# A change to a kernel

A Trainium2 kernel in raw Bass. Each change is traced through the code before it is run; then its result is given, and at the end why.

## The inputs

From the reference program:

~~~python
D_MODEL = 1024
BATCH = 1
SEQ = 512
DEPTH = 1
D_MIX = D_MODEL
HEAD_DIM = 64
RWKV_WIDTH = D_MIX // 2
SB_WIDTH = D_MIX - RWKV_WIDTH
RWKV_HEADS = RWKV_WIDTH // HEAD_DIM
SB_HEADS = SB_WIDTH // HEAD_DIM
DECAY_LORA = 64
ICLR_LORA = 64
SHIFT_COLS = 3 * RWKV_WIDTH + DECAY_LORA + ICLR_LORA
RWKV_COLS = SHIFT_COLS + RWKV_WIDTH
SB_COLS = 4 * SB_WIDTH
IN_COLS = RWKV_COLS + SB_COLS
Q_BLOCK = 128
NORM_EPS = 1e-6
GN_EPS = 64e-5
N_MIXERS = 4
CHUNK = 64
CONV_K = 5
PLE_DIM = 256
GDN_QK_HEADS = 8
GDN_V_HEADS = 16
GDN_HEAD_DIM = 128
GDN_KEY_WIDTH = GDN_QK_HEADS * GDN_HEAD_DIM
GDN_VAL_WIDTH = GDN_V_HEADS * GDN_HEAD_DIM
GDN_CONV_CH = 2 * GDN_KEY_WIDTH + GDN_VAL_WIDTH
GDN_IN = GDN_CONV_CH + GDN_VAL_WIDTH + 4 * GDN_V_HEADS
M2_D_INNER = 2 * D_MODEL
M2_HEAD_DIM = 64
M2_HEADS = M2_D_INNER // M2_HEAD_DIM
M2_GROUPS = 4
M2_HEADS_PER_GROUP = M2_HEADS // M2_GROUPS
M2_STATE = 128
M2_CONV_CH = M2_D_INNER + 2 * M2_GROUPS * M2_STATE
HG_EXPAND = 128
GLA_HEADS = 4
def setup_inputs(seed=0):
    out = dict(first_inputs(seed))
    for name, value in second_inputs(seed + 1).items():
        if name != "x":
            out[name + "_2"] = value
    return out
def setup_inputs(seed=0):
    import zlib
    import numpy as np
    out = dict(_drawn_inputs(seed))
    spreads = {}
    factors = {'decay_w2': 3.48,
     'k_k': 6.434,
     'k_a': 4.229,
     'rwkv_ln_w': 4.797,
     'rwkv_ln_b': 7.968,
     'sb_norm_g': 4.571,
     'gdn_norm_w_2': 5.218,
     'moe_b_group_2': 140.477,
     'moe_b_router_2': 18.805}
    for name, (base, spread) in spreads.items():
        noise = np.random.default_rng([zlib.crc32(name.encode()), seed]).standard_normal(out[name].shape)
        drawn = base * np.exp(spread * noise) if base else spread * noise
        out[name] = jnp.asarray(drawn.astype(out[name].dtype))
    for name, factor in factors.items():
        out[name] = (out[name] * factor).astype(out[name].dtype)
    return out
~~~

## The kernel

This version passes the check below. Parts that the changes do not touch are left out, as marked.

~~~python
from contextlib import ExitStack
import math
import numpy as np
import concourse.bass as bass
from concourse import mybir
F32 = mybir.dt.float32
BF16 = mybir.dt.bfloat16
U8 = mybir.dt.uint8
U32 = mybir.dt.uint32
I32 = mybir.dt.int32
ALU = mybir.AluOpType
ACT = mybir.ActivationFunctionType
X_AXIS = mybir.AxisListType.X
P = 128
SEQ, D = 512, 1024
NT = SEQ // P
ND = D // P
# ... lines 18 to 29 left out
NEXP, NGRP, EPG, HID = 32, 4, 8, 256
PLE = 256
# ... lines 32 to 40 left out
    def step(self, name=None):
        self.k += 1
        if name is not None:
            self.names[name] = self.k
        n, self.owed = 1 + self.owed, 0
        return self.sem, self.unit * n
# ... lines 47 to 57 left out
    def at(self, name, i=None):
        if "steps" in self.names or "per iteration" in self.names:
            return self.sem, self.value(self.names[name], i)
        return self.sem, self.value(self.names.get(name, 1), i)
    def last(self):
        return self.sem, self.value(self.k, self.i)
    def end(self, i=None):
        if i is None:
            return self.sem, self.unit * self.names.get("steps", 1)
        return self.sem, (i + 2) * (self.unit * (self.per or 1))
# ... lines 68 to 75 left out
def bcast(ap, n):
    return ap.unsqueeze(2).to_broadcast([ap.shape[0], ap.shape[1], n])
def repeat(ap, n):
    return ap.unsqueeze(1).to_broadcast([ap.shape[0], n, ap.shape[1]])
def build(nc, a, out, book):
# ... lines 81 to 91 left out
    ident = sb("ident", [P, P])
    ones = sb("ones", [P, P])
# ... lines 94 to 96 left out
    LT = sb("LT", [P, P])
# ... lines 98 to 106 left out
    arena = sb("arena", [P, 20480])
    mask_by, mask_of = sb("mask_by", [P, P], BF16), sb("mask_of", [P, P], BF16)
    ps = ctx.enter_context(nc.psum_tensor("ps", [P, 8, 512], F32))
    FIXED, FSLOTS = 4, P // 2
    FIXED_GROUPS = ((0, 32, 0), (32, 32, 0), (64, 32, 1), (96, 32, 1))
    GROUPS = ((0, 32, 0), (32, 32, 0), (64, 32, 0), (96, 32, 1))
    BIG = (NEXP - FIXED) // 2
    SMALL = NEXP - BIG
    MAXT = max((2 * SEQ + BIG * 95) // 96, (2 * SEQ * SMALL // NEXP + SMALL * 31) // 32)
    MAXIT = (MAXT + 1) // 2
    NTAB = 2 * MAXIT + 2
# ... lines 118 to 120 left out
    cut = [0]
    def take(*shape):
        n = math.prod(shape)
        ap = arena[:, cut[0]:cut[0] + n]
        cut[0] += n
        assert cut[0] <= arena.shape[1], cut[0]
        if len(shape) == 2:
            return ap.rearrange("p (a b) -> p a b", a=shape[0])
        if len(shape) == 3:
            return ap.rearrange("p (a b c) -> p a b c", a=shape[0], b=shape[1])
        if len(shape) == 4:
            return ap.rearrange("p (a b c d) -> p a b c d", a=shape[0], b=shape[1], c=shape[2])
        return ap
# ... lines 134 to 149 left out
    cut[0] = 7172
# ... lines 151 to 155 left out
    gate = sb("gate", [P, D])
# ... lines 157 to 173 left out
        for q, (c0, n) in enumerate(PIECES):
# ... lines 175 to 180 left out
        for name, at, n in PARAMS:
# ... lines 182 to 207 left out
        def link(ins, name=None):
            ins.then_inc(*su_pool.step(name))
            pool.wait_ge(*su_pool.last())
# ... lines 211 to 283 left out
        def link(ins, name=None):
            ins.then_inc(*su_dve.step(name))
            dve.wait_ge(*su_dve.last())
# ... lines 287 to 315 left out
        link(dve.scalar_tensor_tensor(out=gs, in0=modc[:, 8:16], scalar=1.0, in1=par[:, PAR_G:PAR_G + 8],
                                      op0=ALU.add, op1=ALU.mult), "scales")
# ... lines 318 to 325 left out
    cut[0] = 0
# ... lines 327 to 356 left out
    HALF = (slice(0, HD), slice(HD, P))
    QUARTER = [slice(r * QB, r * QB + QB) for r in range(4)]
    WID = [SEQ - j * P for j in range(NT)]
    OFF = (0, 512, 1024, 896)
# ... lines 361 to 408 left out
        for j, c0 in enumerate(wq_cols):
# ... lines 410 to 693 left out
        def link(ins, name=None):
            ins.then_inc(*S.step(name))
            act.wait_ge(*S.last())
        after(act, SETUP[:2])
        S = lo_act
# ... lines 699 to 714 left out
        S = rw_act
# ... lines 716 to 723 left out
            def weights(h):
                act.wait_ge(*rw_pe.at(f"sb R {h}", n))
                act.activation(wt[:, h, :], ZP[h], ACT.Exp).then_inc(*rw_act.step(f"sb weights {h}"))
# ... lines 727 to 817 left out
        def link(ins, name=None):
            ins.then_inc(*S.step(name))
            pool.wait_ge(*S.last())
        after(pool, SETUP)
        S = lo_pool
# ... lines 823 to 834 left out
        S = rw_pool
# ... lines 836 to 854 left out
        def link(ins, name=None):
            ins.then_inc(*S.step(name))
            dve.wait_ge(*S.last())
# ... lines 858 to 860 left out
        S = lo_dve
# ... lines 862 to 864 left out
        link(dve.scalar_tensor_tensor(out=lora, in0=lora, scalar=mu, in1=loraraw[:, 1:SEQ + 1], op0=ALU.mult, op1=ALU.add))
# ... lines 866 to 876 left out
        S = rw_dve
# ... lines 878 to 1000 left out
    cut[0] = 0
# ... lines 1002 to 1064 left out
        def link(ins, name=None):
            ins.then_inc(*o1_dve.step(name))
            dve.wait_ge(*o1_dve.last())
# ... lines 1068 to 1088 left out
    cut[0] = 0
# ... lines 1090 to 1130 left out
    gate_rows = nc.dram_tensor("gate_rows", (HD, SEQ), F32, kind="Internal").ap()
# ... lines 1132 to 1137 left out
    last = Stage(steps("last_head_products"), steps("last_head_vector"), steps("last_head_scalar"),
                 ago=Stage(loop.pe, loop.dve, loop.act, LOOPS - 1))
# ... lines 1140 to 1147 left out
    def across(m):
        for e in range(2):
            to, of = QUARTER[2 * e:2 * e + 2][::1 if m % 4 < 2 else -1]
# ... lines 1151 to 1156 left out
    def _(sp):
        sp.wait_ge(*o1_pe.at("y 3 1"))
        qkv_cols = ((0, 0, P), (P, D, P), (2 * P, 2 * D, 2 * P))
        for dst, c0, each in qkv_cols:
# ... lines 1161 to 1169 left out
        for d in range(2):
            rows = gate_rows.flatten().rearrange("(a n) -> a n", a=1)[:, 48 * d * SEQ:(48 * d + 2) * SEQ]
            sp.dma_start(XD[:, 2 * d:2 * d + 2, :].rearrange("p b t -> p (b t)"), rows.to_broadcast([P, 2 * SEQ])).then_inc(gr_in.sem, 16)
        sp.wait_ge(*first.pe.at("projected"))
        for dst, c0, each in qkv_cols:
# ... lines 1175 to 1177 left out
        def gate_sums_in(n):
            for d in range(2):
                at = slice((48 * d + 2 * n) * SEQ, (48 * d + 2 * n + 2) * SEQ) if isinstance(n, int) else bass.ds(n * 2 * SEQ + 48 * SEQ * d, 2 * SEQ)
                rows = gate_rows.flatten().rearrange("(a n) -> a n", a=1)[:, at]
# ... lines 1182 to 1200 left out
    def _(pe):
# ... lines 1202 to 1329 left out
        def levels(s, scan):
            for lv in range(1, LEVELS):
                top, joined = lv == LEVELS - 1, lv == LEVELS - 2
                for st in range(3):
                    if st < 2:
# ... lines 1335 to 1340 left out
                        if top:
                            for m in (0, 2, 1, 3, 4, 6, 5, 7):
                                to, of = HALF if m % 4 < 2 else HALF[::-1]
# ... lines 1344 to 1476 left out
        def link(ins, S, name=None):
            ins.then_inc(*S.step(name))
            act.wait_ge(*S.last())
        after(act, OUT1)
        S = ab_act
# ... lines 1482 to 1689 left out
    def _(dve):
        def link(ins, S, name=None):
            ins.then_inc(*S.step(name))
            dve.wait_ge(*S.last())
        after(dve, OUT1)
        S = ab_dve
# ... lines 1696 to 1713 left out
        def gate_sums():
            dve.wait_ge(*ab_pe.at("sums"))
            sums = ps[:, 1, 0:256].rearrange("p (t c) -> p t c", t=NT)
            link(dve.tensor_copy(pre[:, 3, :, :], sums[:, :, 0:32]), S)
            link(dve.tensor_copy(pre[:, 6, :, :], sums[:, :, 32:64]), S)
            link(dve.tensor_tensor(pre[:, 5, :, :], pre[:, 6, :, :], pre[:, 3, :, :], ALU.subtract), S, "sums")
# ... lines 1720 to 1725 left out
        def taps_of(s):
            if s.ago:
                dve.wait_ge(*s.dve.last())
            src = tapsof.rearrange("p n w j -> p n (w j)")[:, next_head(s, 1), :].rearrange("p a c -> p (a c)")
            link(dve.tensor_scalar(taps.rearrange("p w j -> p (w j)"), src, 1.0, None, ALU.mult), s.dve, "taps")
        def columns(s):
            two = next_head(s, 2)
            src = pre[:, 0:3, :, :].rearrange("p q t (d h) -> p (q t d) h", d=2)[:, :, two]
            link(dve.tensor_scalar(pcg[:, 0:3, :, :].rearrange("p q t (d e) -> p (q t d) e", d=2), src, 1.0, None, ALU.mult), s.dve, "columns")
        def scan_columns(s, scan):
            if scan:
                dve.wait_ge(*s.act.at(f"qS {NT - 1}", s.i))
            src = pre[:, 3:7, :, :].rearrange("p q t (d h) -> p (q t d) h", d=2)[:, :, next_head(s, 2)]
            dve.tensor_scalar(pcg[:, 3:7, :, :].rearrange("p q t (d e) -> p (q t d) e", d=2), src, 1.0, None, ALU.mult)\
               .then_inc(*s.dve.step("scan columns"))
        def convolve(s, j):
            raw = ps[:, 6 + PLACE[j] % 2, :]
            dve.wait_ge(*s.act.at(f"centre {j}", s.i))
            for w in (1, 3, 0, 4):
                off = w - TAPS // 2
                to = slice(max(0, -off), SEQ - max(0, off))
                of = slice(max(0, off), SEQ - max(0, -off))
# ... lines 1748 to 1980 left out
    cut[0] = 0
    sets = [take(6 * ND * HID), W[:].rearrange("p h n -> p (h n)")]
    lng, lnb = take(2, D), take(2, D)
# ... lines 1984 to 1987 left out
    rb = take(NGRP + NEXP)
    lg = take(NT, NGRP + NEXP)
    desc = take(EPG)
    ohg, gex, geq = take(NT, NGRP), take(NT, NGRP), take(NT, NGRP)
    prod = take(NT * NGRP, EPG)
    e8, e8b, eq8, oh1, oh2 = [take(NT, EPG) for _ in range(5)]
# ... lines 1994 to 2020 stand in the diff
    wpp = hTall[:, 0:2 * D].rearrange("p (k n) -> p k n", k=2)
    pT = hTall[:, 2 * D:3 * D].rearrange("p (k t) -> p k t", k=2)
    idxu = sb("idxu", [P, NTAB], U32)
    idxf = sb("idxf", [P, 2], U32)
    etab = sb("etab", [1, 2 * NTAB], I32)
    nit = sb("nit", [1, 1], I32)
# ... lines 2027 to 2029 left out
    yd = nc.dram_tensor("expert_rows", (2 * SEQ, D), F32, kind="Internal").ap()
    ring = [sets[1][:, 4096 * s:4096 * s + 4096].rearrange("p (k n) -> p k n", k=4) for s in range(3)]
    w_out2 = a["gdn_w_out_2"][0].rearrange("(k p) n -> p k n", p=P)
    o2_pe, o2_dve, o2_act, o2_pool = steps("out2_products"), steps("out2_vector"), steps("out2_scalar"), steps("out2_pool")
    o2_in = [sem(f"out2_weights_in{s}") for s in range(3)]
    ln_in, rt_in, x2_out, p_in = sem("layernorm_in"), sem("router_in"), sem("x2_rows_out"), sem("p_in")
    KW = ND * HID
    KINDS = ("gate", "up", "down")
    fixed_in = [[sem(f"fixed_{n}_in{b}") for b in range(2)] for n in KINDS]
# ... lines 2039 to 2046 stand in the diff
        t, h = bank // 2, bank % 2
        for k in range(lo, hi):
            pe.matmul(ps[:, bank, :], yT[:, k, t * P:(t + 1) * P], ring[0][:, k, 512 * h:512 * h + 512], start=(k == 0), stop=False)
    def layernorm(dve, act_steps, S, t, which, name, eps, halves):
        def link(ins, n=None):
            ins.then_inc(*S.step(n))
            dve.wait_ge(*S.last())
# ... lines 2054 to 2059 left out
        link(dve.scalar_tensor_tensor(out=xtok[:, t, :], in0=xtok[:, t, :], scalar=mv[:, t, 0:1], in1=lng[:, which, :],
                                      op0=ALU.subtract, op1=ALU.mult))
        dve.wait_ge(*act_steps.at(f"{name} rstd {t}"))
        link(dve.scalar_tensor_tensor(out=xtok[:, t, :], in0=xtok[:, t, :], scalar=lrs[:, t:t + 1], in1=lnb[:, which, :],
                                      op0=ALU.mult, op1=ALU.add), f"{name} {t}")
# ... lines 2065 to 2067 left out
        act.wait_ge(*S.last())
        act.activation(lrs[:, t:t + 1], lrs[:, t:t + 1], ACT.Exp, scale=-0.5).then_inc(*S.step(f"{name} rstd {t}"))
    @runs("sync")
# ... lines 2071 to 2077 stand in the diff
                sp.dma_start(x2d[k * SEQ + t * P:k * SEQ + (t + 1) * P, :], xtok[:, t, :]).then_inc(x2_out, 16)
        sp.wait_ge(*loop.pe.at("projected", LOOPS - 1))
        for c in range(4):
# ... lines 2081 to 2085 left out
            if c == 3:
                sp.wait_ge(*o2_pe.at("y 0"))
            sp.dma_start(ring[c % 3], w_out2[:, 4 * c:4 * c + 4, :]).then_inc(o2_in[c % 3], 16)
        for w in range(2):
            for dst, name in ((lng, "ln_g_2"), (lnb, "ln_b_2")):
                sp.dma_start(dst[:, w, :], flat(name)[:, w * D:(w + 1) * D].to_broadcast([P, D])).then_inc(ln_in, 16)
        for dst, name, c0, n in ((wr, "moe_w_group_2", 0, NGRP), (wr, "moe_w_router_2", NGRP, NEXP)):
# ... lines 2093 to 2100 stand in the diff
        sp.wait_ge(*o2_pe.at("y 2"))
        fixed_load(1, 2)
        for t in range(NT - 1):
            keep_rows(t)
        sp.wait_ge(*o2_pe.at(f"h {NT - 1}"))
# ... lines 2106 to 2112 stand in the diff
            pe.wait_ge(*o2_dve.at(f"x2 {t}"))
            for k in range(ND):
                mm = pe.transpose(ps[:, 2 * t + k // 4, P * (k % 4):P * (k % 4) + P], xtok[:, t, k * P:(k + 1) * P], ident[:])
            mm.then_inc(*o2_pe.step(f"x^T {t}"))
        def logits(t):
            pe.wait_ge(*o2_act.at(f"hT {t}"))
            for k in range(ND):
                mm = pe.matmul(ps[:, 0, NL * t:NL * t + NL], hT[:, k, t * P:(t + 1) * P], wr[:, k, :], start=(k == 0), stop=(k == ND - 1))
            return mm
        NL = NGRP + NEXP
        after(pe, GDN)
        for c in range(4):
            pe.wait_ge(o2_in[c % 3], 16 * (c // 3 + 1))
            for t in range(NT):
                if c == 3 and t == NT - 1:
                    turn_x2(0)
                for h in range(2):
# ... lines 2130 to 2135 left out
                    if c == 3:
                        mm.then_inc(*o2_pe.step(f"h {t}" if h else f"half {t}"))
            if c < 3:
                mm.then_inc(*o2_pe.step(f"y {c}"))
# ... lines 2140 to 2163 stand in the diff
            act.wait_ge(*o2_pe.at(f"x^T {t}"))
            act.activation(hT[:, :, t * P:(t + 1) * P], ps[:, 2 * t:2 * t + 2, :].rearrange("p b (k c) -> p (b k) c", k=4), ACT.Copy)\
               .then_inc(*o2_act.step(f"hT {t}"))
        after(act, GDN)
        rsqrt_of(act, o2_dve, o2_act, 0, "x2")
        rsqrt_of(act, o2_dve, o2_act, 1, "x2")
        keep_xT(0)
        rsqrt_of(act, o2_dve, o2_act, 2, "x2")
        keep_xT(1)
# ... lines 2173 to 2180 stand in the diff
        act.activation(dd, dd, ACT.Exp).then_inc(*o2_act.step("exp experts"))
        o2_act.close()
    @runs("gpsimd")
    def _(pool):
        after(pool, GDN)
        for j in range(EPG):
# ... lines 2187 to 2193 stand in the diff
        pool.wait_ge(*o2_pe.at(f"h {NT - 1}"))
        pool.memset(xg, 0.0).then_inc(*o2_pool.step("token rows zeroed"))
        o2_pool.close()
    ex = {e: steps(f"experts_{n}") for e, n in (("pe", "products"), ("dve", "vector"), ("act", "scalar"), ("pool", "pool"))}
    ex0 = {e: steps(f"fixed_tiles_{n}") for e, n in (("pe", "products"), ("dve", "vector"), ("act", "scalar"), ("pool", "pool"))}
    ex_w = [[steps(f"experts_{n}_in{b}", 16) for b in range(2)] for n in KINDS]
    ex_g = [sem(f"experts_tokens_in{b}") for b in range(2)]
    ex_y = [sem(f"experts_rows_out{b}") for b in range(2)]
# ... lines 2202 to 2205 left out
    def clamp(dve, b, i):
        S = of_tile("dve", i)
        dve.wait_ge(*of_tile("pe", i).at(f"gate {b}", i))
# ... lines 2209 to 2212 left out
        S = of_tile("dve", i)
# ... lines 2214 to 2219 left out
        S = of_tile("dve", i)
# ... lines 2221 to 2226 left out
    def _(dve):
        def link(ins, name=None):
            ins.then_inc(*o2_dve.step(name))
            dve.wait_ge(*o2_dve.last())
        def first_max(onehot, x, m, eq, n):
            link(dve.tensor_reduce(m, x, X_AXIS, ALU.max))
            link(dve.tensor_tensor(eq, x, bcast(m, n), ALU.is_equal))
            link(dve.tensor_tensor(eq, eq, repeat(desc[:, 0:n], NT), ALU.mult))
            link(dve.tensor_reduce(wa, eq, X_AXIS, ALU.max))
            link(dve.tensor_tensor(onehot, eq, bcast(wa, n), ALU.is_equal))
        after(dve, GDN)
        dve.wait_ge(ln_in, 64)
        for t in range(NT):
            def add_mixed(h):
                hs = slice(512 * h, 512 * h + 512)
                dve.wait_ge(*o2_pe.at(f"h {t}" if h else f"half {t}"))
                link(dve.scalar_tensor_tensor(out=xtok[:, t, hs], in0=xtok[:, t, hs], scalar=ALPHA, in1=ps[:, 2 * t + h, :],
                                              op0=ALU.mult, op1=ALU.add))
            layernorm(dve, o2_act, o2_dve, t, 0, "x2", LN_EPS, add_mixed)
        dve.wait_ge(*o2_pe.at("logits"))
        dve.wait_ge(rt_in, 64)
# ... lines 2248 to 2314 stand in the diff
        link(dve.tensor_tensor(picked, pick8, repeat(code, 2 * NT), ALU.mult))
        link(dve.tensor_reduce(st_, picked, X_AXIS, ALU.add))
        link(dve.tensor_scalar(ia, st_, 1024.0, None, ALU.is_ge))
# ... lines 2318 to 2326 stand in the diff
        link(dve.tensor_tensor(qk_, qk_, fac8, ALU.mult))
        link(dve.tensor_tensor(pk_, rd, qk_, ALU.subtract))
        link(dve.tensor_scalar(ia, ia, -96.0, 96.0, ALU.mult, ALU.add))
        link(dve.tensor_tensor(pk_, pk_, ia, ALU.add))
        link(dve.tensor_tensor(Ak, repeat(iota, 2 * NT), bcast(pk_, P), ALU.is_equal))
        link(dve.tensor_tensor(Bk, repeat(iota[:, 0:NTAB], 2 * NT), bcast(st_, NTAB), ALU.is_equal))
        link(dve.tensor_tensor(Bk, Bk, bcast(tok8, NTAB), ALU.mult), "rows")
# ... lines 2334 to 2336 left out
        dve.wait_ge(*ex0["pe"].at("indices"))
        link(dve.tensor_scalar(idxu[:], ps[:, 7, 0:NTAB], float(NOROW), None, ALU.add), "tokens")
        dve.wait_ge(*o2_act.at("exp groups"))
        link(dve.tensor_reduce(gsum4, gex, X_AXIS, ALU.add))
        dve.wait_ge(*o2_act.at("exp experts"))
# ... lines 2342 to 2351 left out
        n_it = iterations(dve)
        S = ex["dve"]
# ... lines 2354 to 2360 left out
    def iterations(eng):
        eng.wait_ge(*o2_dve.at("tables"))
# ... lines 2363 to 2366 left out
    def _(sp):
# ... lines 2368 to 2370 left out
        n_it = iterations(sp)
        for s in loads:
            s.credit(sp)
        with sp.Fori(0, n_it) as i:
            for s in loads:
                s.begin(i)
# ... lines 2377 to 2383 stand in the diff
            for s in loads:
# ... lines 2385 to 2402 stand in the diff
        S = ex0["pool"]
        pool.wait_ge(*o2_dve.at("fixed tokens"))
        pool.wait_ge(x2_out, 32 * NT)
        gather(0, idxf[:, 0:1], S, (fixed_g[0], 16))
        gather(1, idxf[:, 1:2], S, (fixed_g[1], 16))
        pool.wait_ge(*o2_dve.at("tokens"))
        pool.wait_ge(fixed_g[0], 16)
        pool.wait_ge(*ex0["pe"].at("first xg^T"))
        gather(0, idxu[:, 0:1], S, (ex_g[0], 16))
        pool.wait_ge(fixed_g[1], 16)
# ... lines 2413 to 2420 stand in the diff
        S.credit(pool)
        with pool.Fori(0, n_it) as i:
            S.begin(i)
            for b in range(2):
                pool.wait_ge(*ex["pe"].at(f"xg^T {b}", i if b else i - 1))
# ... lines 2426 to 2434 stand in the diff
        def turn(b):
# ... lines 2436 to 2445 stand in the diff
            for f in range(2):
                mm = pe.transpose(ps[:, 4, f * P:(f + 1) * P], gh[:, b, :].rearrange("p (c f) -> p f c", f=2)[:, f, :], ident[:])
            return mm
        def down(b, groups):
# ... lines 2450 to 2456 left out
        S = ex0["pe"]
        pe.wait_ge(fixed_g[0], 16)
        turn(0).then_inc(*S.step("first xg^T"))
        for b in range(2):
            o = 1 - b
# ... lines 2462 to 2468 stand in the diff
                    mm = pe.matmul(ps[:, 7, 0:NTAB], Ak[:, j, :], Bk[:, j, :], start=(j == 0), stop=(j == 2 * NT - 1))
                mm.then_inc(*S.step("indices"))
                pe.wait_ge(fixed_g[1], 16)
# ... lines 2472 to 2474 left out
            pe.wait_ge(*ex0["dve"].at(f"hidden {b}"))
            turn_hidden(b).then_inc(*S.step(f"h^T {b}"))
            pe.wait_ge(*ex0["act"].at(f"h^T {b}"))
            pe.wait_ge(fixed_in[2][b], 32)
            if b:
                pe.wait_ge(*ex0["dve"].at("y 0"))
            down(b, FIXED_GROUPS).then_inc(*S.step(f"down {b}"))
        S.close()
        o2_pe.close()
        n_it = iterations(pe)
        S = ex["pe"]
# ... lines 2486 to 2505 left out
    def _(act):
# ... lines 2507 to 2526 left out
        n_it = iterations(act)
        S = ex["act"]
# ... lines 2529 to 2533 left out
    yg = yTall.rearrange("p (t k d) -> p t k d", t=NT, k=2)
    co_in = [[sem(f"combine_in{t}_{k}") for k in range(2)] for t in range(NT)]
# ... lines 2536 to 2539 left out
    fin_pe, fin_dve, fin_act = steps("last_products"), steps("last_vector"), steps("last_scalar")
    co_pool = steps("combine_pool")
# ... lines 2542 to 2544 left out
    def _(pool):
        n_it = iterations(pool)
        for e in ("pe", "dve", "act"):
            pool.wait_ge(*ex[e].end(n_it - 1))
        for b in range(2):
            pool.wait_ge(ex_g[b], 16 * n_it + 16)
            pool.wait_ge(ex_y[b], 16 * n_it + 16)
        pool.tensor_tensor(spare2[:, 2:3], ones[:, 0:1], ones[:, 0:1], ALU.mult).then_inc(*co_pool.step("rows out"))
        co_pool.close()
# ... lines 2554 to 2565 stand in the diff
        sp.wait_ge(stores, 16 * len(PARTS))
# ... lines 2567 to 2575 stand in the diff
                for k in range(2):
                    mm = pe.matmul(ps[:, 2 * t + h, :], pT[:, k, t * P:(t + 1) * P], wpp[:, k, 512 * h:512 * h + 512], start=(k == 0),
                                   stop=(k == 1))
            mm.then_inc(*fin_pe.step(f"proj {t}"))
        def turn_x(t):
            pe.wait_ge(*fin_dve.at(f"x3 {t}"))
            pe.wait_ge(*fin_act.at(f"xT {t - 1}" if t else f"proj {NT - 1}"))
            for k in range(ND):
                mm = pe.transpose(ps[:, 6 + k // 4, P * (k % 4):P * (k % 4) + P], xtok[:, t, k * P:(k + 1) * P], ident[:])
            mm.then_inc(*fin_pe.step(f"x^T {t}"))
        turn_x(0)
        pe.wait_ge(fin_in, 16)
        for t in range(NT):
# ... lines 2589 to 2592 left out
            for h in range(2):
# ... lines 2594 to 2596 left out
                mm.then_inc(*fin_pe.step(f"gate {t}" if h else f"half {t}"))
                if h == 0 and t < NT - 1:
                    turn_x(t + 1)
        fin_pe.close()
    @runs("scalar")
    def _(act):
        def link(ins, name=None):
            ins.then_inc(*fin_act.step(name))
# ... lines 2605 to 2614 stand in the diff
               .then_inc(*fin_act.step(f"xT {t}"))
        def sigmoid_x(t, c0, n):
            act.wait_ge(*fin_dve.at(f"clamped {t} {c0}"))
# ... lines 2618 to 2626 left out
        for t, c0, n in PARTS:
# ... lines 2628 to 2632 left out
    def _(dve):
        def link(ins, name=None):
            ins.then_inc(*fin_dve.step(name))
            dve.wait_ge(*fin_dve.last())
# ... lines 2637 to 2648 left out
        n_it = iterations(dve)
# ... lines 2650 to 2684 left out
def compose(nc, names, shapes, dtypes):
    args = {n: nc.dram_tensor(f"in_{n}_dram", s, d, kind="ExternalInput").ap() for n, s, d in zip(names, shapes, dtypes)}
    return args, nc.dram_tensor("out_0_dram", (1, SEQ, D), F32, kind="ExternalOutput").ap()
# ... lines 2688 to 2707 left out
~~~

## The check

Each version is built for the chip and then run in the instruction-level simulator with its race detector on. The run must end, and the outputs must be finite and agree with the reference within bounds. A version can fail by a data race, a semaphore race, a deadlock, NaN or inf, wrong values, a read of memory that it has not written, or a refusal by the build. The simulator fills memory that was never written with NaN and refuses most reads of bytes that still belong to an earlier tile.

## Change 1, to the kernel above

~~~diff
--- before.py
+++ after.py
@@ -1994,27 +1994,25 @@
     gmax, gsum4, v1, v2, dd, wa, wb = [take(NT) for _ in range(7)]
     pick = take(2, NT, NEXP)
     both = take(NT, NEXP)
-    sums = take(NT + 1, NEXP)
     cnt, starts, held_by, key, pos, big, code = [take(NEXP) for _ in range(7)]
     iota = take(P)
     tok8 = take(2 * NT)
     rk, rd, lim, st_, qk_, pk_, ia, fac8, r3, neg = [take(2 * NT) for _ in range(10)]
-    etf = take(2 * NTAB)
-    tmp1 = take(MAXIT)
+    nf = take(1)
     cm, tiles2, ends2, starts2 = [take(2, NEXP) for _ in range(4)]
     picked = take(2 * NT, NEXP)
     rows_b = take(2 * NT, FIXED)
-    shared_at = cut[0]
+    pkf, rkf = take(2 * NT, FIXED), take(2 * NT)
+    cmpd, keyc = take(NEXP), take(1)
+    cmpt, etf, pidx = take(2, NEXP), take(2), take(1)
     gh = take(2, HID)
     hgT = take(2, 2, P)
-    ptok = arena[:, shared_at:shared_at + NT * PLE].rearrange("p (t c) -> p t c", t=NT)
+    ptok = lng[:, 0, :].rearrange("p (t c) -> p t c", t=NT)
     yTall = yT[:].rearrange("p k t -> p (k t)")
     hTall = hT[:].rearrange("p k t -> p (k t)")
     xg = yTall[:, 0:2 * D].rearrange("p (b d) -> p b d", b=2)
     xgT = yTall[:, 2 * D:4 * D].rearrange("p (b k t) -> p b k t", b=2, k=ND)
     yrow = yTall[:, 4 * D:6 * D].rearrange("p (b d) -> p b d", b=2)
-    cmp32 = yTall[:, 4 * D:4 * D + NEXP * NEXP].rearrange("p (a b) -> p a b", a=NEXP)
-    cmpt = yTall[:, 4 * D:4 * D + 2 * NTAB * NEXP].rearrange("p (a b) -> p a b", b=NEXP)
     Ak = yTall[:, 6 * D:7 * D].rearrange("p (j r) -> p j r", j=2 * NT)
     Bk = yTall[:, 7 * D:7 * D + 2 * NT * NTAB].rearrange("p (j n) -> p j n", j=2 * NT)
     rows_a = yTall[:, 7 * D + 512:8 * D].rearrange("p (j r) -> p j r", j=2 * NT)
@@ -2039,8 +2037,10 @@
     fin_p_in = sem("last_projection_in")
     def piece(b, j, lane):
         return sets[b][:, KW * (2 * j + lane):KW * (2 * j + lane) + KW]
-    def weights(b, j, lane):
-        return piece(b, j, lane).rearrange("p (k n) -> p k n", k=(ND, ND, 2)[j])
+    def fixed_piece(b, j, lane):
+        return hTall[:, KW * lane:KW * lane + KW] if (b, j) == (0, 0) else piece(b, j, lane)
+    def weights(b, j, lane, of=piece):
+        return of(b, j, lane).rearrange("p (k n) -> p k n", k=(ND, ND, 2)[j])
     def expert_rows(name, e):
         return a[name][0].rearrange("g e (p k) n -> (g e) p (k n)", p=P)[bass.ds(e, 1)].rearrange("a p n -> p (a n)")
     def first_part(pe, bank, lo, hi):
@@ -2071,7 +2071,7 @@
     def _(sp):
         def fixed_load(b, j):
             for lane in range(2):
-                sp.dma_start(piece(b, j, lane), expert_rows(f"moe_w_{KINDS[j]}_2", 2 * b + lane)).then_inc(fixed_in[j][b], 16)
+                sp.dma_start(fixed_piece(b, j, lane), expert_rows(f"moe_w_{KINDS[j]}_2", 2 * b + lane)).then_inc(fixed_in[j][b], 16)
         def keep_rows(t):
             sp.wait_ge(*o2_dve.at(f"x2 {t}"))
             for k in range(2):
@@ -2093,8 +2093,7 @@
             sp.dma_start(dst[:, :, c0:c0 + n], a[name][0].rearrange("(k p) n -> p k n", p=P)).then_inc(rt_in, 16)
         for name, c0, n in (("moe_b_group_2", 0, NGRP), ("moe_b_router_2", NGRP, NEXP)):
             sp.dma_start(rb[:, c0:c0 + n], flat(name).to_broadcast([P, n])).then_inc(rt_in, 16)
-        sp.dma_start(ptok, a["p_2"][0, 0].rearrange("(t p) c -> p t c", p=P)).then_inc(p_in, 16)
-        for j in range(3):
+        for j in range(1, 3):
             fixed_load(0, j)
         sp.wait_ge(*o2_pe.at("y 1"))
         fixed_load(1, 1)
@@ -2106,7 +2105,8 @@
         fixed_load(1, 0)
         keep_rows(NT - 1)
         sp.wait_ge(*o2_pe.at("logits"))
-        sp.dma_start(wpp, a["pe_w_proj_2"][0].rearrange("(k p) n -> p k n", p=P)).then_inc(fin_p_in, 16)
+        fixed_load(0, 0)
+        sp.dma_start(ptok, a["p_2"][0, 0].rearrange("(t p) c -> p t c", p=P)).then_inc(p_in, 16)
     @runs("tensor")
     def _(pe):
         def turn_x2(t):
@@ -2140,24 +2140,28 @@
         turn_x2(1)
         turn_x2(2)
         pe.wait_ge(rt_in, 64)
-        for t in range(NT - 1):
-            logits(t)
+        logits(0)
+        logits(1)
         turn_x2(NT - 1)
+        logits(2)
         logits(NT - 1).then_inc(*o2_pe.step("logits"))
-        pe.wait_ge(p_in, 16)
+        pe.wait_ge(*o2_dve.at("picks"))
+        for t in range(NT):
+            pe.matmul(ps[:, 7, (t + 1) * NEXP:(NT + 1) * NEXP].rearrange("p (n e) -> p n e", e=NEXP), ones[:], repeat(both[:, t, :], NT - t),
+                      start=(t == 0), stop=False, skip_group_check=True)
+        pe.matmul(ps[:, 7, 0:NT * NEXP], LT[:], both.rearrange("p t e -> p (t e)"), start=False, stop=True, skip_group_check=True)\
+          .then_inc(*o2_pe.step("ranks"))
         for k in range(2):
-            for t in range(NT):
-                mm = pe.transpose(ps[:, 4 + k, t * P:(t + 1) * P], ptok[:, t, k * P:(k + 1) * P], ident[:])
-        mm.then_inc(*o2_pe.step("p^T"))
-        pe.wait_ge(*o2_dve.at("picks"))
-        pe.matmul(ps[:, 7, 0:NT * NEXP], LT[:], both.rearrange("p t e -> p (t e)"), start=True, stop=False)
-        pe.wait_ge(*o2_dve.at("sums"))
-        pe.matmul(ps[:, 7, 0:NT * NEXP], ones[:], sums[:, 0:NT, :].rearrange("p t e -> p (t e)"), start=False, stop=True)
-        pe.matmul(ps[:, 7, NT * NEXP:(NT + 1) * NEXP], ones[:], sums[:, NT, :], start=True, stop=True).then_inc(*o2_pe.step("ranks"))
-        pe.wait_ge(*o2_dve.at("fixed rows"))
-        for j in range(2 * NT):
-            mm = pe.matmul(ps[0:FSLOTS, 6, 0:FIXED], rows_a[:, j, :], rows_b[:, j, :], start=(j == 0), stop=(j == 2 * NT - 1))
+            pe.wait_ge(*o2_dve.at(f"fixed rows {k}"))
+            for j in range(NT * k, NT * k + NT):
+                mm = pe.matmul(ps[0:FSLOTS, 6, 0:FIXED], rows_a[:, j, :], rows_b[:, j, :], start=(j == 0), stop=(j == 2 * NT - 1))
         mm.then_inc(*o2_pe.step("fixed indices"))
+        pe.wait_ge(*o2_dve.at("compared"))
+        pe.matmul(ps[:, 5, 0:NEXP], ones[0:NEXP, :], cmpd[0:NEXP, :], start=True, stop=True).then_inc(*o2_pe.step("order"))
+        pe.wait_ge(*o2_dve.at("table ends"))
+        for lane in range(2):
+            mm = pe.matmul(ps[0:1, 4, NTAB * lane:NTAB * lane + NTAB], etf[:, lane:lane + 1], ident[:, 0:NTAB], start=True, stop=True)
+        mm.then_inc(*o2_pe.step("table"))
     @runs("scalar")
     def _(act):
         def keep_xT(t):
@@ -2173,8 +2177,6 @@
         keep_xT(2)
         rsqrt_of(act, o2_dve, o2_act, 3, "x2")
         keep_xT(3)
-        act.wait_ge(*o2_pe.at("p^T"))
-        act.activation(pT, ps[:, 4:6, :], ACT.Copy).then_inc(*o2_act.step("p^T"))
         act.wait_ge(*o2_dve.at("shifted groups"))
         act.activation(gex, gex, ACT.Exp).then_inc(*o2_act.step("exp groups"))
         act.wait_ge(*o2_dve.at("v2 - v1"))
@@ -2187,7 +2189,7 @@
             pool.memset(desc[:, j:j + 1], float(EPG - j)).then_inc(*o2_pool.step())
         pool.iota(iota, [[1, P]], base=0, channel_multiplier=0, allow_small_or_imprecise_dtypes=True).then_inc(*o2_pool.step())
         pool.iota(tok8, [[P, 2 * NT]], base=-NOROW, channel_multiplier=1, allow_small_or_imprecise_dtypes=True).then_inc(*o2_pool.step())
-        pool.memset(sums[:, 0, :], 0.0).then_inc(*o2_pool.step())
+        pool.iota(pidx, [[0, 1]], base=0, channel_multiplier=1, allow_small_or_imprecise_dtypes=True).then_inc(*o2_pool.step())
         pool.memset(held_by, 0.0).then_inc(*o2_pool.step())
         pool.wait_ge(*o2_pool.last())
         pool.memset(held_by[:, 0:FIXED], float(FSLOTS)).then_inc(*o2_pool.step("constants"))
@@ -2248,67 +2250,81 @@
         dve.wait_ge(*o2_pool.at("constants"))
         link(dve.tensor_tensor(lg, ps[:, 0, 0:NT * (NGRP + NEXP)].rearrange("p (t c) -> p t c", t=NT), repeat(rb, NT), ALU.add))
         gl, el = lg[:, :, 0:NGRP], lg[:, :, NGRP:NGRP + NEXP]
-        first_max(ohg, gl, gmax, geq, NGRP)
-        link(dve.tensor_tensor(gex, gl, bcast(gmax, NGRP), ALU.subtract), "shifted groups")
-        for t in range(NT):
-            dve.tensor_tensor(prod[:, NGRP * t:NGRP * t + NGRP, :], el[:, t, :].rearrange("p (g j) -> p g j", g=NGRP),
-                              bcast(ohg[:, t, :], EPG), ALU.mult).then_inc(*o2_dve.step())
-        dve.wait_ge(*o2_dve.last())
+        def by_group(ap):
+            return ap.rearrange("p t (g j) -> p t g j", g=NGRP)
+        def over_experts(ap):
+            return ap.unsqueeze(3).to_broadcast([P, NT, NGRP, EPG])
+        def over_groups(ap):
+            return ap.unsqueeze(2).to_broadcast([P, NT, NGRP, EPG])
+        ROUND = 2.0 ** 23
+        def nearest(out, x):
+            link(dve.tensor_scalar(out, x, ROUND, ROUND, ALU.add, ALU.subtract))
+        link(dve.tensor_reduce(gmax, gl, X_AXIS, ALU.max))
+        link(dve.tensor_tensor(gex, gl, bcast(gmax, NGRP), ALU.subtract))
+        link(dve.scalar_tensor_tensor(out=geq, in0=gex, scalar=0.0, in1=repeat(desc[:, 0:NGRP], NT), op0=ALU.is_equal, op1=ALU.mult),
+             "shifted groups")
+        link(dve.tensor_reduce(wa, geq, X_AXIS, ALU.max))
+        link(dve.tensor_tensor(ohg, geq, bcast(wa, NGRP), ALU.is_equal))
+        link(dve.tensor_tensor(prod.rearrange("p (t g) j -> p t g j", t=NT), by_group(el), over_experts(ohg), ALU.mult))
         link(dve.tensor_reduce(e8, prod.rearrange("p (t g) j -> p t j g", t=NT), X_AXIS, ALU.add))
         first_max(oh1, e8, v1, eq8, EPG)
         link(dve.scalar_tensor_tensor(out=e8b, in0=oh1, scalar=-1e30, in1=e8, op0=ALU.mult, op1=ALU.add))
         first_max(oh2, e8b, v2, eq8, EPG)
+        link(dve.tensor_tensor(e8b, oh1, oh2, ALU.add))
+        link(dve.tensor_tensor(by_group(both), over_experts(ohg), over_groups(e8b), ALU.mult), "picks")
         for k, oh in ((0, oh1), (1, oh2)):
-            for t in range(NT):
-                dve.tensor_tensor(pick[:, k, t, :].rearrange("p (g j) -> p g j", g=NGRP), bcast(ohg[:, t, :], EPG),
-                                  repeat(oh[:, t, :], NGRP), ALU.mult).then_inc(*o2_dve.step())
+            dve.tensor_tensor(by_group(pick[:, k, :, :]), over_experts(ohg), over_groups(oh), ALU.mult).then_inc(*o2_dve.step())
         dve.wait_ge(*o2_dve.last())
-        link(dve.tensor_tensor(both, pick[:, 0, :, :], pick[:, 1, :, :], ALU.add), "picks")
-        for t in range(NT):
-            link(dve.tensor_tensor(sums[:, t + 1, :], sums[:, t, :], both[:, t, :], ALU.add), "sums")
         pick8 = pick.rearrange("p k t e -> p (k t) e")
         link(dve.tensor_tensor(rows_b, pick8[:, :, 0:FIXED], bcast(tok8, FIXED), ALU.mult))
         link(dve.tensor_tensor(dd, v2, v1, ALU.subtract), "v2 - v1")
+        ranks = ps[:, 7, 0:NT * NEXP].rearrange("p (t e) -> p t e", t=NT)
         dve.wait_ge(*o2_pe.at("ranks"))
         for k in range(2):
-            dve.tensor_tensor(picked[:, NT * k:NT * k + NT, :], pick[:, k, :, :],
-                              ps[:, 7, 0:NT * NEXP].rearrange("p (t e) -> p t e", t=NT), ALU.mult).then_inc(*o2_dve.step())
+            dve.tensor_tensor(pkf[:, NT * k:NT * k + NT, :], pick[:, k, :, 0:FIXED], ranks[:, :, 0:FIXED], ALU.mult).then_inc(*o2_dve.step())
         dve.wait_ge(*o2_dve.last())
-        link(dve.tensor_reduce(rk, picked, X_AXIS, ALU.add))
-        link(dve.tensor_tensor(rows_a, repeat(iota[:, 0:FSLOTS], 2 * NT), bcast(rk, FSLOTS), ALU.is_equal), "fixed rows")
+        link(dve.tensor_reduce(rkf, pkf, X_AXIS, ALU.add))
+        for k in range(2):
+            js = slice(NT * k, NT * k + NT)
+            dve.tensor_tensor(rows_a[:, js, :], repeat(iota[:, 0:FSLOTS], NT), bcast(rkf[:, js], FSLOTS), ALU.is_equal)\
+               .then_inc(*o2_dve.step(f"fixed rows {k}"))
         link(dve.tensor_tensor(cnt, ps[:, 7, NT * NEXP:(NT + 1) * NEXP], held_by, ALU.subtract))
         link(dve.tensor_scalar(cnt, cnt, 0.0, None, ALU.max))
         link(dve.scalar_tensor_tensor(out=key, in0=cnt, scalar=float(NEXP), in1=iota[:, 0:NEXP], op0=ALU.mult, op1=ALU.subtract))
-        link(dve.tensor_tensor(cmp32, repeat(key, NEXP), bcast(key, NEXP), ALU.is_gt))
+        link(dve.tensor_tensor(cmpd[0:NEXP, :], key[0:NEXP, :], ident[0:NEXP, 0:NEXP], ALU.mult))
+        link(dve.tensor_reduce(keyc[0:NEXP, :], cmpd[0:NEXP, :], X_AXIS, ALU.add))
+        link(dve.tensor_scalar(cmpd[0:NEXP, :], key[0:NEXP, :], keyc[0:NEXP, 0:1], None, ALU.is_lt), "compared")
         dve.wait_ge(*o2_pe.at("fixed indices"))
         for lane in range(2):
             dve.tensor_scalar(idxf[FSLOTS * lane:FSLOTS * lane + FSLOTS, :], ps[0:FSLOTS, 6, lane:FIXED:2], float(NOROW), None, ALU.add)\
                .then_inc(*o2_dve.step("fixed tokens"))
-        link(dve.tensor_reduce(pos, cmp32, X_AXIS, ALU.add))
-        link(dve.tensor_scalar(big, pos, float(BIG), None, ALU.is_lt))
-        link(dve.tensor_tensor(cm[:, 0, :], big, cnt, ALU.mult))
+        place = ps[:, 5, 0:NEXP]
+        dve.wait_ge(*o2_pe.at("order"))
+        link(dve.scalar_tensor_tensor(out=cm[:, 0, :], in0=place, scalar=float(BIG), in1=cnt, op0=ALU.is_lt, op1=ALU.mult))
         link(dve.tensor_tensor(cm[:, 1, :], cnt, cm[:, 0, :], ALU.subtract))
-        link(dve.tensor_scalar(cm[:, 1, :], cm[:, 1, :], 3.0, None, ALU.mult))
-        link(dve.tensor_scalar(tiles2, cm, 0.0, None, ALU.is_gt))
-        for j in range(1, 6):
-            link(dve.scalar_tensor_tensor(out=tiles2, in0=cm, scalar=float(96 * j), in1=tiles2, op0=ALU.is_gt, op1=ALU.add))
+        for L, m in ((0, 96), (1, 32)):
+            dve.tensor_scalar(tiles2[:, L, :], cm[:, L, :], (m - 1) / 2, 1.0 / m, ALU.add, ALU.mult).then_inc(*o2_dve.step())
+        dve.wait_ge(*o2_dve.last())
+        nearest(tiles2, tiles2)
         for L in range(2):
-            link(dve.tensor_tensor_scan(ends2[:, L, :], ones[:, 0:NEXP], tiles2[:, L, :], 0.0, ALU.mult, ALU.add))
-        link(dve.tensor_tensor(etf[0:1, 0:1], ends2[0:1, 0, NEXP - 1:NEXP], ends2[0:1, 1, NEXP - 1:NEXP], ALU.max))
-        link(dve.tensor_scalar(tmp1[0:1, 0:MAXIT], iota[0:1, 0:MAXIT], 2.0, etf[0:1, 0:1], ALU.mult, ALU.is_lt))
-        link(dve.tensor_reduce(etf[0:1, 0:1], tmp1[0:1, 0:MAXIT], X_AXIS, ALU.add))
-        link(dve.tensor_copy(nit[:], etf[0:1, 0:1]))
-        for L in range(2):
-            dve.tensor_tensor(cmpt[0:1, L * NTAB:(L + 1) * NTAB, :], bcast(iota[0:1, 0:NTAB], NEXP), repeat(ends2[0:1, L, :], NTAB), ALU.is_ge)\
-               .then_inc(*o2_dve.step())
+            dve.tensor_tensor_scan(ends2[:, L, :], ones[:, 0:NEXP], tiles2[:, L, :], 0.0, ALU.mult, ALU.add).then_inc(*o2_dve.step())
         dve.wait_ge(*o2_dve.last())
-        link(dve.tensor_reduce(etf[0:1, :], cmpt[0:1, :, :], X_AXIS, ALU.add))
-        link(dve.tensor_scalar(etab[:], etf[0:1, :], float(NEXP - 1), None, ALU.min), "tables")
+        link(dve.tensor_scalar(cmpt, ends2, pidx[:, 0:1], None, ALU.is_le))
+        link(dve.tensor_reduce(etf, cmpt, X_AXIS, ALU.add), "table ends")
+        link(dve.tensor_tensor(nf[0:1, :], ends2[0:1, 0, NEXP - 1:NEXP], ends2[0:1, 1, NEXP - 1:NEXP], ALU.max))
+        link(dve.tensor_scalar(nf[0:1, :], nf[0:1, :], 0.5, 0.25, ALU.mult, ALU.add))
+        nearest(nit[:], nf[0:1, :])
+        dve.wait_ge(*o2_pe.at("table"))
+        link(dve.tensor_scalar(etab[:], ps[0:1, 4, 0:2 * NTAB], float(NEXP - 1), None, ALU.min), "tables")
+        link(dve.tensor_scalar(big, place, float(BIG), None, ALU.is_lt))
         link(dve.tensor_tensor(starts2, ends2, tiles2, ALU.subtract))
-        link(dve.tensor_tensor(starts, starts2[:, 0, :], starts2[:, 1, :], ALU.subtract))
+        link(dve.scalar_tensor_tensor(out=starts, in0=starts2[:, 0, :], scalar=1024.0, in1=starts2[:, 1, :], op0=ALU.add, op1=ALU.subtract))
         link(dve.tensor_tensor(starts, starts, big, ALU.mult))
-        link(dve.tensor_tensor(starts, starts, starts2[:, 1, :], ALU.add))
-        link(dve.scalar_tensor_tensor(out=code, in0=big, scalar=1024.0, in1=starts, op0=ALU.mult, op1=ALU.add))
+        link(dve.tensor_tensor(code, starts, starts2[:, 1, :], ALU.add))
+        for k in range(2):
+            dve.tensor_tensor(picked[:, NT * k:NT * k + NT, :], pick[:, k, :, :], ranks, ALU.mult).then_inc(*o2_dve.step())
+        dve.wait_ge(*o2_dve.last())
+        link(dve.tensor_reduce(rk, picked, X_AXIS, ALU.add))
         link(dve.tensor_reduce(lim, pick8[:, :, 0:FIXED], X_AXIS, ALU.add))
         link(dve.scalar_tensor_tensor(out=rd, in0=lim, scalar=-float(FSLOTS), in1=rk, op0=ALU.mult, op1=ALU.add))
         link(dve.tensor_scalar(neg, rd, 0.0, -4096.0, ALU.is_lt, ALU.mult))
@@ -2318,9 +2334,8 @@
         link(dve.scalar_tensor_tensor(out=st_, in0=ia, scalar=-1024.0, in1=st_, op0=ALU.mult, op1=ALU.add))
         link(dve.tensor_scalar(fac8, ia, -2.0, 3.0, ALU.mult, ALU.add))
         link(dve.tensor_tensor(r3, rd, fac8, ALU.mult))
-        link(dve.tensor_scalar(qk_, r3, 96.0, None, ALU.is_ge))
-        for j in range(2, 6):
-            link(dve.scalar_tensor_tensor(out=qk_, in0=r3, scalar=float(96 * j), in1=qk_, op0=ALU.is_ge, op1=ALU.add))
+        link(dve.tensor_scalar(qk_, r3, -95.0 / 2, 1.0 / 96, ALU.add, ALU.mult))
+        nearest(qk_, qk_)
         link(dve.tensor_tensor(st_, st_, qk_, ALU.add))
         link(dve.tensor_tensor(st_, st_, neg, ALU.add))
         link(dve.tensor_scalar(fac8, ia, 64.0, 32.0, ALU.mult, ALU.add))
@@ -2377,7 +2392,8 @@
             for b in range(2):
                 e = [expert(2 * i + b, lane) for lane in range(2)]
                 for j in range(3):
-                    sp.wait_ge(*ex0["pe"].at(f"{KINDS[j]} {b}"))
+                    if (b, j) != (0, 0):
+                        sp.wait_ge(*ex0["pe"].at(f"{KINDS[j]} {b}"))
                     sp.wait_ge(*ex["pe"].at(f"{KINDS[j]} {b}", i - 1))
                     for lane in range(2):
                         sp.dma_start(piece(b, j, lane), expert_rows(f"moe_w_{KINDS[j]}_2", e[lane])).then_inc(*ex_w[j][b].step("in"))
@@ -2385,18 +2401,20 @@
                 s.close()
     @runs("gpsimd")
     def _(pool):
-        def column(dst, src, S):
+        def column(dst, src, S, made=None):
             pool.tensor_tensor(spare2[:, 0:1], ones[:, 0:1], ones[:, 0:1], ALU.mult).then_inc(*S.step())
             pool.tensor_copy(icol[:, dst:dst + 1], src).then_inc(*S.step())
             pool.wait_ge(*S.last())
+            if made:
+                pool.wait_ge(*made)
             pool.tensor_tensor(spare2[:, 1:2], ones[:, 0:1], ones[:, 0:1], ALU.mult).then_inc(*S.step())
         def gather(b, src, S, then):
             column(b, src, S)
             pool.indirect_dma_start(out=xg[:, b, :], out_offset=None, in_=x2d,
                                     in_offset=bass.IndirectOffsetOnAxis(ap=icol[:, b:b + 1], axis=0),
                                     bounds_check=2 * SEQ - 1, oob_is_err=False).then_inc(*then)
-        def scatter(b, src, S, then):
-            column(2 + b, src, S)
+        def scatter(b, src, S, made, then):
+            column(2 + b, src, S, made)
             pool.indirect_dma_start(out=yd, out_offset=bass.IndirectOffsetOnAxis(ap=icol[:, 2 + b:3 + b], axis=0),
                                     in_=yrow[:, b, :], in_offset=None,
                                     bounds_check=2 * SEQ - 1, oob_is_err=False).then_inc(*then)
@@ -2413,8 +2431,7 @@
         pool.wait_ge(*ex0["pe"].at("xg^T 1"))
         gather(1, idxu[:, 1:2], S, (ex_g[1], 16))
         for b in range(2):
-            pool.wait_ge(*ex0["dve"].at(f"y {b}"))
-            scatter(b, idxf[:, b:b + 1], S, (ex_y[b], 16))
+            scatter(b, idxf[:, b:b + 1], S, ex0["dve"].at(f"y {b}"), (ex_y[b], 16))
         S.close()
         n_it = iterations(pool)
         S = ex["pool"]
@@ -2426,9 +2443,8 @@
                 pool.wait_ge(*ex0["pe"].end())
                 pool.wait_ge(*S.last())
                 gather(b, idxu[:, bass.ds(2 * i + 2 + b, 1)], S, (ex_g[b], 16))
-                pool.wait_ge(*ex["dve"].at(f"y {b}", i))
                 pool.wait_ge(ex_y[b], 16 * (i + 1))
-                scatter(b, idxu[:, bass.ds(2 * i + b, 1)], S, (ex_y[b], 16))
+                scatter(b, idxu[:, bass.ds(2 * i + b, 1)], S, ex["dve"].at(f"y {b}", i), (ex_y[b], 16))
             S.close()
     @runs("tensor")
     def _(pe):
@@ -2436,10 +2452,10 @@
             for k in range(ND):
                 mm = pe.transpose(ps[:, k // 4, P * (k % 4):P * (k % 4) + P], xg[:, b, :].rearrange("p (c k) -> p k c", k=ND)[:, k, :], ident[:])
             return mm
-        def projection(b, j, groups):
+        def projection(b, j, groups, of=piece):
             for k in range(ND):
                 for c0, m, lane in groups:
-                    mm = pe.matmul(ps[c0:c0 + m, 2 + j, 0:HID], xgT[:, b, k, c0:c0 + m], weights(b, j, lane)[:, k, :], start=(k == 0),
+                    mm = pe.matmul(ps[c0:c0 + m, 2 + j, 0:HID], xgT[:, b, k, c0:c0 + m], weights(b, j, lane, of)[:, k, :], start=(k == 0),
                                    stop=(k == ND - 1))
             return mm
         def turn_hidden(b):
@@ -2462,7 +2478,7 @@
             pe.wait_ge(*ex0["act"].at("xg^T 1" if b else "first xg^T"))
             for j in range(2):
                 pe.wait_ge(fixed_in[j][b], 32)
-                projection(b, j, FIXED_GROUPS).then_inc(*S.step(f"{KINDS[j]} {b}"))
+                projection(b, j, FIXED_GROUPS, fixed_piece).then_inc(*S.step(f"{KINDS[j]} {b}"))
             if b == 0:
                 pe.wait_ge(*o2_dve.at("rows"))
                 for j in range(2 * NT):
@@ -2554,12 +2570,13 @@
     @runs("sync")
     def _(sp):
         n_it = iterations(sp)
+        sp.wait_ge(*ex0["pe"].at("gate 0"))
+        sp.dma_start(wpp, a["pe_w_proj_2"][0].rearrange("(k p) n -> p k n", p=P)).then_inc(fin_p_in, 16)
         sp.wait_ge(*ex["pe"].at("down 0", n_it - 1))
         sp.dma_start(wpg, a["pe_w_gate_2"][0].rearrange("(k p) n -> p k n", p=P)).then_inc(fin_in, 16)
         sp.wait_ge(*co_pool.at("rows out"))
         for t in range(NT):
-            for k in range(2):
-                sp.dma_start(yg[:, t, k, :], yd[k * SEQ + t * P:k * SEQ + (t + 1) * P, :]).then_inc(co_in[t][k], 16)
+            sp.dma_start(yg[:, t, 0, :], yd[t * P:(t + 1) * P, :]).then_inc(co_in[t][0], 16)
         for t, c0, n in PARTS:
             sp.wait_ge(*fin_dve.at(f"out {t} {c0}"))
             sp.dma_start(out[0, t * P:(t + 1) * P, c0:c0 + n], xtok[:, t, c0:c0 + n]).then_inc(stores, 16)
@@ -2567,9 +2584,14 @@
     @runs("tensor")
     def _(pe):
         n_it = iterations(pe)
+        pe.wait_ge(*ex["act"].end(n_it - 1))
+        pe.wait_ge(p_in, 16)
+        for k in range(2):
+            for t in range(NT):
+                mm = pe.transpose(ps[:, k, t * P:(t + 1) * P], ptok[:, t, k * P:(k + 1) * P], ident[:])
+        mm.then_inc(*fin_pe.step("p^T"))
         pe.wait_ge(*ex["dve"].end(n_it - 1))
-        pe.wait_ge(*ex["act"].end(n_it - 1))
-        pe.wait_ge(*o2_act.at("p^T"))
+        pe.wait_ge(*fin_act.at("p^T"))
         pe.wait_ge(fin_p_in, 16)
         for t in range(NT):
             for h in range(2):
@@ -2605,10 +2627,16 @@
             act.wait_ge(*fin_act.last())
         n_it = iterations(act)
         act.wait_ge(*ex["pe"].end(n_it - 1))
+        act.wait_ge(*fin_pe.at("p^T"))
+        act.activation(pT, ps[:, 0:2, :], ACT.Copy).then_inc(*fin_act.step("p^T"))
         for t in range(NT):
             act.wait_ge(*fin_pe.at(f"proj {t}"))
             act.activation(pproj[:, t, :].rearrange("p (h c) -> p h c", h=2), ps[:, 2 * t:2 * t + 2, :], ACT.Copy)\
                .then_inc(*fin_act.step(f"proj {t}"))
+            if t == 0:
+                act.wait_ge(*co_pool.at("rows out"))
+                for i in range(NT):
+                    act.dma_start(yg[:, i, 1, :], yd[SEQ + i * P:SEQ + (i + 1) * P, :]).then_inc(co_in[i][1], 16)
         def keep_x(t):
             act.wait_ge(*fin_pe.at(f"x^T {t}"))
             act.activation(xT[:, t, :, :].rearrange("p k c -> p (k c)").rearrange("p (h c) -> p h c", h=2), ps[:, 6:8, :], ACT.Copy)\
~~~

### Trace

1. Hunks in order.
- Scratch: `sums`, `tmp1`, `cmp32` go. `nf`, `pkf`, `rkf`, `cmpd`, `keyc`, `cmpt`, `etf`, `pidx` come; `ptok` moves to `lng[:, 0, :]`.
- `fixed_piece`: gate weights of fixed tile 0 move to `hTall`.
- sync: `fixed_load(0, 0)` and the `ptok` load follow "logits"; `wpp` moves to the last stage.
- tensor: logits reordered; ranks in bank 7 by five matmuls; new matmuls in banks 5 ("order") and 4 ("table"); p^T moves out.
- scalar: p^T copy moves to the last stage, banks 0 and 1.
- gpsimd: `iota` of `pidx`; `column` takes a late wait `made`.
- vector: group-wise products, `nearest` rounding, table built by matmul, `qk_` by rounding.
- expert loop: no wait on fixed "gate 0" for (0, 0).
- last stage: `yg` loads split between sync and scalar; p^T added.

2. Does `ptok` in `lng[:, 0, :]` overwrite live data? It holds NT*PLE = 1024 = D columns. Layernorm 0 reads `lng[:, 0]` before "x2 t". "logits" needs "hT 3", which needs "x^T 3", which needs "x2 3". So all four reads precede the load.

3. Does `hTall` fit the gate weights? Two lanes of KW = 2048 give 4096 columns, and hT has 8*512 = 4096. The load follows "logits", the last reader of hT. The projection waits `fixed_in[0][0]` at 32, which is two increments of 16. `wpp` then waits `ex0["pe"].at("gate 0")`. pT is written after `fin_pe` "p^T", which TensorE completes after gate 0, since matmuls complete in program order. The expert loads of (0, 0) go to `sets[0]`, which the fixed gate no longer reads, so the dropped wait has no reader to protect there.

4. Logits order: `turn_x2(3)` writes banks 6 and 7 and waits "x2 3". The vector engine needs only "h 3" and scalar rstd 3 for that. Scalar does hT 2 before rstd 3, which needs x^T 2, already issued. No cycle.

5. Ranks in bank 7. t=0 has `start=True` over columns 32..160 with both[0] four times; t=1 adds to 64..160, t=2 to 96..160, t=3 to 128..160. LT then covers 0..128 with `start=False`. The Trainium skill's PSUM page says such a write overwrites where the bit is clear and adds where it is set. Columns 0..32 are clear and get overwritten; 32..128 add. Columns 128..160 hold the totals. The bank's earlier owner, x^T 3, was copied out before "hT 3", which logits(3) waited for. The values hold.

6. Group choice: `gex` is 0 exactly at the maximum, so `geq` equals the old product. "shifted groups" sits on the step that reads `gex`, so scalar's in-place Exp follows it. `e8b` is rewritten after the second `first_max` is finished by `link`. The `both` product gives ohg times (oh1+oh2). The broadcasts have three free dims with equal shapes.

7. Fixed rows: `rows_a` halves carry their own steps, and `rows_b` is linked earlier in the same counter. TensorE waits each half before reading j = 0..3 and 4..7.

8. Order: `cmpd` holds key times identity, and the reduce leaves key_p. Then `is_lt` gives key[c] < key_p, and the ones matmul over 32 partitions counts keys greater than key[c], which is what `cmp32` counted. Bank 5 was last read through hT 2, awaited by logits(2).

9. Tables: etf[p, L] = number of ends ≤ p. A matmul with K = 128, M = 1 and identity 128 by NTAB turns it into a row. MAXT = max(24, 35) = 35, MAXIT = 18, NTAB = 38, so two lanes take 76 columns of bank 4. `turn_hidden(0)` writes bank 4 only after "rows", which follows both the `etab` read and the second `place` read.

10. `nearest` adds and subtracts ROUND = 2^23. The skill gives the Vector engine FP32 internal compute. From 2^23 up the spacing is 1; just below 2^23 it is 0.5. So is every argument nonnegative?
- tiles2: (c + 47.5)/96: c=0 gives 0.495 to 0; c=1 gives 0.505 to 1; c=96 gives 1.495 to 1; c=97 gives 2. With 15.5 and 32, likewise. Nonnegative, good.
- nit: n/2 + 0.25: 1 gives 1, 2 gives 1, 3 gives 2. Good.
- qk_: `dve.tensor_scalar(qk_, r3, -95.0 / 2, 1.0 / 96, ALU.add, ALU.mult)`: r3 = 0 gives -47.5/96 = -0.4948, which is negative.

11. Follow r3 = 0. 2^23 - 0.4948 lies below 2^23, where the neighbours are 8388607.5 and 8388608. The nearer is 8388607.5. Subtracting 2^23 leaves -0.5, where the old count of thresholds gave 0. r3 = 23 gives -0.255, again -0.5. r3 = 24 gives -0.2448, which becomes 0. r3 = 96 gives 0.505, which becomes 1. So every r3 from 0 to 23 gets qk_ = -0.5: ranks 0..23 of a big expert (factor 1) and 0..7 of a small one (factor 3).

12. The effect: `st_` becomes tile - 0.5 and `Bk` compares it with integer iota by `is_equal`, so its row is zero. The row's token enters no entry of `idxu`; the slot stays NOROW, and gather and scatter pass over it under the bounds check. These are routed rows not held by fixed tiles. Fixed tiles hold at most 4*64 = 256 of the 1024 rows, so at least 768 remain and every nonempty expert has a rank 0. The loss is certain.

13. What is then read? `yd` is an Internal DRAM tensor of 2*SEQ rows. Its only printed writes are the scatters; no printed line clears it. `yg` loads all of it, both halves. The dropped rows were never written, so the simulator holds NaN there. A zero fill in an unseen line would make it wrong values instead.

14. Remaining places. `made` is awaited before the dummy op and the scatter, so yrow is ready; `ex_y[b]` is awaited before icol is reused. Scalar's `yg[:, i, 1, :]` loads wait "rows out", which follows every ex end. p^T writes banks 0 and 1 after `ex["act"]` ends; proj 0 waits the pT copy. No cycle.

15. Weighing: orderings, banks and spaces close. The one fault is the rounding constant with negative arguments, met on every schedule. It drops expert rows and leaves `yd` rows unwritten, with NaN in them for the `yg` loads. Forecast: NaN first, with the unwritten read and wrong values as the nearest alternatives.

Verdict before the run: it produces NaN or inf (chance of passing: 4 in 100).

### Result

The version produced NaN or inf.

~~~text
NonfiniteError: expert_rows has 129024 nan elements, 98.4375%
~~~

## Trying a fix

Steps 10 to 13 found it. 129024 elements are 126 rows of D = 1024, and 98.4375% makes the read 128 rows of `expert_rows`: 126 were never scattered. `nearest` needs spacing 1 on both sides of its constant, so `ROUND` moves, which serves every caller.

~~~diff
--- before.py
+++ after.py
@@ -2257,5 +2257,5 @@
         def over_groups(ap):
             return ap.unsqueeze(2).to_broadcast([P, NT, NGRP, EPG])
-        ROUND = 2.0 ** 23
+        ROUND = 1.5 * 2.0 ** 23
         def nearest(out, x):
             link(dve.tensor_scalar(out, x, ROUND, ROUND, ALU.add, ALU.subtract))
~~~

With 12582912 as constant, fp32 spacing is 1 above and below, so r3 = 0 gives 0 and r3 = 96 gives 1. No argument is a tie, and `tiles2` and `nit` keep their values. A row held by a fixed tile may get a negative `qk_`, but `neg` still takes its `st_` out of the table. The risk is a second fault that the unwritten rows hid, such as a race in the last stage; the printed orderings make that the smaller weight. Chance of passing: 85 in 100.

The patched version passed the check.

The pass confirms that the rounding constant was the fault, and the patched version was not run on a chip. The patch cures it by changing one number: it adds no wait and gives up no overlap or part of the change. `tiles2` and `nit` share `nearest`, and their arguments are nonnegative, so no other printed place needs mending. The pass does not show which load the message named.

## Why change 1 failed

Adding and subtracting a constant rounds every argument to its nearest integer only where fp32 spacing at the sum is 1, so the constant must leave room below it for negative arguments. The rule is fp32 arithmetic; the Trainium skill's VectorE page states FP32 internal compute. Before the change, threshold comparisons gave `qk_` with no rounding. A chip would be harmed too: the combine would load whatever DRAM held in those rows.

The trace in hindsight. The verdict was right, and by the real cause. Step 10 decided it by asking whether each argument of `nearest` is nonnegative; steps 11 to 13 hold and carry the answer to unwritten rows of `yd`.

Recounted: the band r3 = 0 to 23, MAXT = 35, NTAB = 38, 76 table columns, 768 remaining rows.

Steps 12 and 13 leaned on left-out lines, among them whether an unseen line clears `yd`. The NaN under the name `expert_rows` settles that. The pass with only `ROUND` changed supports the simulator verdict on the rank matmuls, the table and the moved loads; it settles nothing about the chip.

To carry over. When a value is rounded by adding and subtracting a constant, check that fp32 spacing is 1 over the whole range of the sums, negative arguments included: just below 2^23 fp32 keeps halves, so with 2^23 as the constant a small negative value can round to -0.5.
